# A change to a kernel

A Trainium2 kernel in raw Bass. Each change is traced through the code before it is run; then its result is given, and at the end why.

## The inputs

From the reference program:

~~~python
D_MODEL = 1024
BATCH = 1
SEQ = 256
DEPTH = 1
BRANCH_W = D_MODEL // 2
POOL_WINDOWS = (2, 4, 8, 16)
N_POOL_GROUPS = len(POOL_WINDOWS)
POOL_GROUP_W = BRANCH_W // N_POOL_GROUPS
DILATED_GROUPS = ((128, 1), (512, 4), (2048, 16))
N_ATT_GROUPS = len(DILATED_GROUPS)
HEAD_DIM = 64
HEADS_PER_GROUP = BRANCH_W // HEAD_DIM
N_ATT_HEADS = N_ATT_GROUPS * HEADS_PER_GROUP
QKV_W = N_ATT_HEADS * HEAD_DIM
Q_BLOCK = 128
NUM_BUCKETS = 32
MAX_DISTANCE = 1024
IN_W = 2 * BRANCH_W + 3 * QKV_W + BRANCH_W + 2 * D_MODEL
RMS_EPS = 1e-6
NEG_INF = -1e30
DEPTH_2 = 2
N_MIXERS = 2
N_CONV_LAYERS = (DEPTH_2 + N_MIXERS - 1) // N_MIXERS
N_ATTN_LAYERS = DEPTH_2 // N_MIXERS
CONV_WIDTH = 3
N_HEADS = 16
N_KV_HEADS = 4
HEAD_DIM_2 = D_MODEL // N_HEADS
GROUP = N_HEADS // N_KV_HEADS
WINDOW = 128
BLOCK = 128
NEG_INF_2 = -1e30
N_BUCKETS = 32
MAX_DISTANCE_2 = 128
PEER_HEADS = 8
N_KEYS = 128
N_EXPERTS = N_KEYS * N_KEYS
PEER_TOPK = 16
QUERY_DIM = 256
SUB_DIM = QUERY_DIM // 2
def setup_inputs(seed=0):
    out = dict(first_inputs(seed))
    for name, value in second_inputs(seed + 1).items():
        if name != "x":
            out[name + "_2"] = value
    return out
def setup_inputs(seed=0):
    import zlib
    import numpy as np
    out = dict(_drawn_inputs(seed))
    spreads = {}
    factors = {'b_gate': 8.0,
     'attn_norm_g_2': 8.0,
     'attn_sink_2': 8.0,
     'rel_bias_2': 8.0,
     'ffn_norm_g_2': 8.0,
     'peer_w_q_2': 3.716,
     'peer_subkeys_2': 3.732,
     'peer_u_2': 4.127,
     'peer_v_2': 3.7,
     'final_norm_g_2': 2.873}
    for name, (base, spread) in spreads.items():
        noise = np.random.default_rng([zlib.crc32(name.encode()), seed]).standard_normal(out[name].shape)
        drawn = base * np.exp(spread * noise) if base else spread * noise
        out[name] = __import__('jax').numpy.asarray(drawn.astype(out[name].dtype))
    for name, factor in factors.items():
        out[name] = (out[name] * factor).astype(out[name].dtype)
    return out
~~~

## The kernel

This version passes the check below. Parts that the changes do not touch are left out, as marked.

~~~python
from contextlib import ExitStack
import numpy as np
import concourse.bass as bass
from concourse import mybir
F32 = mybir.dt.float32
U32 = mybir.dt.uint32
ALU = mybir.AluOpType
ACT = mybir.ActivationFunctionType
AX_X = mybir.AxisListType.X
P = 128
SEQ = 256
D = 1024
TILES = SEQ // P
KC = D // P
EPS = 1e-6
MASKED = -1e30
ONE = 1
LOWEST = -3e38
# ... lines 19 to 21 left out
A_IN, A_GATE, Q1, K1, V1, B_GATE, G_LOG = 0, 512, 1024, 2560, 4096, 5632, 6144
GROUPS = ((128, 1), (512, 4), (2048, 16))
NG = len(GROUPS)
HEADS1 = 8
HD = 64
POOL_GROUPS = 4
REL = 512
CLASSES = 4
CLASS = SEQ // CLASSES
# ... lines 31 to 39 left out
EXPERTS = NKEYS * NKEYS
UNITS = PEER_HEADS * TILES
GROUP = 2
RING = 8
RING_GROUPS = RING // GROUP
UNIT_GROUPS = TOPK // GROUP
PF_NORM, PF_CONV, PF_ATT, PF_POOL, PF_BG, PF_CW = 0, 8, 16, 24, 28, 44
# ... lines 47 to 53 stand in the diff
KV_FILL, Q_FILLS, OUT_FILL = (1, 12), ((0, 11), (2, 11)), (1, 13)
MIXER_FILLS = (((0, 7), (1, 7)), ((1, 10), (2, 9)))
PARTS = ((0, 0), (0, 0), (1, 0), (2, 0), (3, 0), (0, 1), (1, 1), (2, 1), (3, 1))
NPARTS = len(PARTS)
PART_SLOTS = {2: (1, 2, 3, 4), 3: (16, 17, 18, 19), 4: (23, 25, 27, 29), 5: (32, 34, 36, 38), 6: (41, 43, 45, 47),
              7: (50, 52, 54, 56), 8: (60, 62, 64, 66)}
QUERY_AT = {n: (part, m) for part, at_groups in PART_SLOTS.items() for m, n in enumerate(at_groups)}
# ... lines 61 to 66 left out
def landed_value(b, use):
    return 16 * sum(FILLS[b][:use + 1])
def done_value(b, use):
    return sum(1 for u in range(use + 1) if (b, u) not in FREED_BY)
def step(norm, tile):
    return NORMS.index((norm, tile)) + 1
# ... lines 73 to 77 left out
def bucket_table():
# ... lines 79 to 81 left out
    for n, (window, dil) in enumerate(GROUPS):
        apart = CLASSES * ((CLASS - 1) - np.arange(2 * CLASS)) if n else rel
# ... lines 84 to 86 left out
def constants():
    c = np.zeros((P, C_ALL), np.float32)
    c[:, C_ID:C_ID + P] = np.eye(P)
# ... lines 90 to 96 left out
def build(nc, A, out):
    with ExitStack() as ctx:
        def sb(name, shape, dt=F32):
            return ctx.enter_context(nc.sbuf_tensor(name, shape, dt))
        def sem(name):
            return ctx.enter_context(nc.semaphore(name))
        bias_rows1 = nc.dram_tensor("bias_rows1", [HEADS1, ROWS1], F32)
        bias_rows2 = nc.dram_tensor("bias_rows2", [HEADS2, REL], F32)
        ps = [ctx.enter_context(nc.psum_tensor(f"ps{i}", [P, 1024], F32)) for i in range(4)]
        psA, psB, psC, psD = ps
        wbuf = sb("wbuf", [P, 3, KC, 512])
        x = sb("x", [P, TILES, D])
        xn = sb("xn", [P, TILES, D])
        hT = sb("hT", [P, KC, SEQ])
        gain_row = sb("gain_row", [P, D])
        pf = sb("pf", [P, PF_ALL])
        const = sb("const", [P, C_ALL])
        rb = sb("rb", [P, 24 + HEADS2])
        sinks = sb("sinks", [P, HEADS2])
        sumsq = sb("sumsq", [P, TILES])
        meansq = sb("meansq", [P, TILES])
        root = sb("root", [P, TILES])
        rinv = sb("rinv", [P, TILES])
        small = sb("small", [P, 64])
        arena = sb("arena", [P, 30720])
        ident = const[:, C_ID:C_ID + P]
        inv_count = const[:, C_INV:C_INV + 4 * SEQ].rearrange("p (g t) -> p g t", g=4)
        iota16 = const[:, C_IOTA:C_IOTA + TOPK]
        def at(first, *shape):
            n = int(np.prod(shape))
            v = arena[:, first:first + n]
            if len(shape) == 2:
                v = v.rearrange("p (a b) -> p a b", a=shape[0])
            elif len(shape) == 3:
                v = v.rearrange("p (a b c) -> p a b c", a=shape[0], b=shape[1])
            return v
        bias1 = at(0, TILES, HEADS1, ATT1)
        hT4 = at(6144, KC, TILES, 3 * CLASS)
        q1 = at(9216, NG, SEQ)
        k1 = at(9984, NG, SEQ)
        v1 = at(10752, TILES, NG * P)
        prob1 = at(11520, 4, ATT1)
        probT1 = at(13056, 4, 3, P)
        att1 = at(15360, TILES, BRANCH)
        bucket = at(16384, ROWS1 + REL)
        row1 = at(18432, ROWS1)
# ... lines 143 to 148 stand in the diff
        win4 = at(18560, 4, SEQ + 2 * PAD)
        win8 = at(19648, 4, SEQ + 2 * PAD)
        pooled = at(20736, 4, SEQ)
        gate_a = at(21760, 4 * SEQ)
        gate_b = at(22784, 4 * SEQ)
        sig_a = at(23808, 4 * SEQ)
        sig_b = at(24832, 4 * SEQ)
# ... lines 156 to 159 left out
        merged = at(2048, KC, SEQ)
# ... lines 161 to 164 left out
        cT = at(7688, KC, SEQ)
# ... lines 166 to 168 left out
        w4 = at(18464, KC, 512)
        scores = at(24320, TILES, 2 * PEER_HEADS, NKEYS)
# ... lines 171 to 189 left out
        wo2 = (at(4112, KC, 512), at(8208, KC, 512))
        w1 = at(24320, KC, 256)
        qT = at(18464, KC, SEQ)
        kT2 = at(20512, 2, SEQ)
        v2 = at(21024, TILES, 256)
# ... lines 195 to 197 left out
        x_loaded = [sem(f"x_loaded{t}") for t in range(TILES)]
        const_loaded = sem("const_loaded")
        ident_loaded = sem("ident_loaded")
        param_loaded = sem("param_loaded")
        sinks_loaded = sem("sinks_loaded")
        rb_cleared = sem("rb_cleared")
        rb_loaded = sem("rb_loaded")
        pads_zero = sem("pads_zero")
        zeros_ready = sem("zeros_ready")
        rows_done = sem("rows_done")
        rows_copied = sem("rows_copied")
        rows_stored = sem("rows_stored")
# ... lines 210 to 215 stand in the diff
        w1_landed = sem("w1_landed")
        gain_loaded = sem("gain_loaded")
        subk_loaded = sem("subk_loaded")
        wpool_loaded = sem("wpool_loaded")
        w_landed = [sem(f"w_landed{b}") for b in range(3)]
        chunk_done = [sem(f"chunk_done{b}") for b in range(3)]
        sumsq_done = sem("sumsq_done")
        xn_done = sem("xn_done")
# ... lines 224 to 228 left out
        q1_copied = sem("q1_copied")
# ... lines 230 to 283 left out
        counts_from_one = [*chunk_done, topk_done]
        def by_class(v):
            return v.rearrange("p g (a r) -> p g r a", r=CLASSES)
        w_in = A["w_in"][0].rearrange("(k p) c -> p k c", p=P)
        def cols(w, first, n):
            return w.rearrange("(k p) c -> p k c", p=P)[:, :, first:first + n]
        TURNED_TO = ((psA, psB), (psC, psD), (psD, psB), (psC, psD), (psA, psB))
# ... lines 291 to 294 left out
        def part_views(layer, part):
# ... lines 296 to 298 left out
            if part < 2 and layer:
                products, keyed = psA[:, 0:512], psA[:, 512:1024]
            else:
                products, keyed = psC[:, buf * 512:(buf + 1) * 512], psD[:, buf * 512:(buf + 1) * 512]
            return (products.rearrange("p (m t) -> p m t", m=4)[:, half], pqT[:, buf, half],
                    keyed.rearrange("p (m n) -> p m n", m=4)[:, half], scores[:, t, 4 * c + half.start:4 * c + half.stop])
        def tile_columns(n, t):
            return TURNED_TO[n][t][:].rearrange("p (c t) -> p c t", c=KC)
# ... lines 307 to 325 stand in the diff
                for b, first in enumerate((Q1, K1, V1)):
                    load_heads(i, b, first)
            def load(b, use, src):
                if (b, use - 1) in FREED_BY:
                    reader, count = FREED_BY[b, use - 1]
                    sp.wait_ge({"queries": queries_done, "q2": q2_done, "kv2": kv2_done}[reader], count)
                else:
                    sp.wait_ge(chunk_done[b], ONE + done_value(b, use - 1))
                sp.dma_start(wbuf[:, b], src).then_inc(w_landed[b], 16)
            load(0, 4, w_in[:, :, A_IN:A_IN + 512])
            load(1, 4, w_in[:, :, A_GATE:A_GATE + 512])
            load(2, 4, w_in[:, :, B_GATE:B_GATE + 512])
            for j in range(2):
                load(0, 5 + j, w_in[:, :, G_LOG + j * 512:G_LOG + (j + 1) * 512])
                load(1, 5 + j, w_in[:, :, G_LOG + D + j * 512:G_LOG + D + (j + 1) * 512])
                sp.wait_ge(chunk_done[2], ONE + 5 + j)
                sp.dma_start(wbuf[:, 2, 0:4], cols(A["w_proj_a"][0], j * 512, 512)).then_inc(w_landed[2], 16)
                sp.dma_start(wbuf[:, 2, 4:8], cols(A["w_proj_b"][0], j * 512, 512)).then_inc(w_landed[2], 16)
            load(0, 7, cols(A["w_out"][0], 0, 512))
            load(1, 7, cols(A["w_out"][0], 512, 512))
            for j in range(2):
                load(0, 8 + j, cols(A["conv_w_in_2"][0], j * 512, 512))
                load(1, 8 + j, cols(A["conv_w_in_2"][0], D + j * 512, 512))
                load(2, 7 + j, cols(A["conv_w_in_2"][0], 2 * D + j * 512, 512))
            load(1, 10, cols(A["conv_w_out_2"][0], 0, 512))
            load(2, 9, cols(A["conv_w_out_2"][0], 512, 512))
            sp.wait_ge(xn_done, step(1, 1))
            sp.dma_start(subk, A["subk"][0].rearrange("p (c n) -> p c n", c=16)).then_inc(subk_loaded, 16)
            sp.dma_start(gain_row[:], A["ffn_norm_g_2"][0].partition_broadcast(P)).then_inc(gain_loaded, 16)
            qkv = A["attn_w_qkv_2"]
            sp.dma_start(w4, cols(A["peer_w_q_2"][0], 3 * 512, 512)).then_inc(w4_landed, 16)
            for c, (b, use) in enumerate(QUERY_FILLS[0]):
                load(b, use, cols(A["peer_w_q_2"][0], c * 512, 512))
# ... lines 359 to 361 left out
            sp.wait_ge(ring_free, RING_GROUPS + UNITS * UNIT_GROUPS)
            for c in range(2):
                sp.dma_start(wo2[c], cols(A["attn_w_o_2"], c * 512, 512)).then_inc(wo2_landed, 16)
            sp.dma_start(bias2[1][:, :, 0:SEQ], bass.AP(bias_rows2, 0, [[1, P], [REL, HEADS2], [1, SEQ]])).then_inc(bias2_loaded[1], 16)
            sp.dma_start(w1, cols(A["peer_w_q_2"][1], 0, 256)).then_inc(w1_landed, 16)
            sp.wait_ge(xn_done, step(3, 1))
            sp.dma_start(gain_row[:], A["ffn_norm_g_2"][1].partition_broadcast(P)).then_inc(gain_loaded, 16)
            sp.wait_ge(keys_done, NPARTS)
            sp.dma_start(subk, A["subk"][1].rearrange("p (c n) -> p c n", c=16)).then_inc(subk_loaded, 16)
            load(*OUT_FILL, cols(A["attn_w_o_2"], 0, 512))
            for c in range(2):
                load(*QUERY_FILLS[1][c], cols(A["peer_w_q_2"][1], c * 512, 512))
            sp.wait_ge(av2_done, 16)
            sp.dma_start(w4, cols(A["attn_w_o_2"], 512, 512)).then_inc(w4_landed, 16)
            load(*QUERY_FILLS[1][2], cols(A["peer_w_q_2"][1], 2 * 512, 512))
            sp.wait_ge(out2_done, 1)
            sp.dma_start(w4, cols(A["peer_w_q_2"][1], 3 * 512, 512)).then_inc(w4_landed, 16)
            sp.wait_ge(xn_done, step(5, 1))
            sp.dma_start(gain_row[:], A["final_norm_g_2"].partition_broadcast(P)).then_inc(gain_loaded, 16)
            for t in range(TILES):
                sp.wait_ge(xn_done, step(6, t))
                sp.dma_start(out[t * P:(t + 1) * P], xn[:, t]).then_inc(out_stored, 16)
            sp.wait_ge(out_stored, 16 * TILES)
        @block.gpsimd
        def _(pool):
# ... lines 387 to 392 stand in the diff
            pool.dma_start(rb[0:32, 24:40], A["rel_bias_2"]).then_inc(rb_loaded, 16)
            pool.dma_start(sinks[:], A["attn_sink_2"][0].partition_broadcast(P)).then_inc(sinks_loaded, 16)
            pool.wait_ge(rows_copied, 2)
            pool.dma_start(bias_rows1.ap(), row1[0:HEADS1, :]).then_inc(rows_stored, 16)
            pool.dma_start(bias_rows2.ap(), row2[0:HEADS2]).then_inc(rows_stored, 16)
            pool.wait_ge(rows_stored, 32)
            for r in range(2):
                half = slice(r * CLASS, (r + 1) * CLASS)
                pool.dma_start(hank0[half], bass.AP(bias_rows1, r, [[CLASSES, CLASS], [ROWS1, HEADS1], [1, REACH]]))\
# ... lines 402 to 409 left out
            pool.dma_start(wpool, A["w_pool"][0].rearrange("g c d -> c g d")).then_inc(wpool_loaded, 16)
            nc.gpsimd.memset(cu[:], 0.0).then_inc(pads_zero, 1)
            def gathers(layer):
                if layer == 0:
                    for b, use in MIXER_FILLS[1]:
                        pool.wait_ge(chunk_done[b], ONE + use + 1)
                else:
                    pool.wait_ge(x_added, 7)
                for unit in range(UNITS * layer, UNITS * (layer + 1)):
                    pool.wait_ge(expert_ready, unit + 1)
                    for g in range(UNIT_GROUPS):
# ... lines 421 to 424 left out
                        for e in range(g * GROUP, (g + 1) * GROUP):
                            pool.indirect_dma_start(ring[:, e % RING], None, A["peer_uv"],
# ... lines 427 to 430 left out
            pool.dma_start(bias2[0][:, :, 0:SEQ], bass.AP(bias_rows2, P, [[1, P], [REL, HEADS2], [1, SEQ]])).then_inc(bias2_loaded[0], 16)
            gathers(1)
        @block.scalar
        def _(act):
            def norm(k, t):
                nc.scalar.activation(xn[:, t], x[:, t], ACT.Square, accum_out=sumsq[:, t:t + 1]).then_inc(sumsq_done, 1)
# ... lines 437 to 464 stand in the diff
                    .then_inc(k1_copied, 1)
                for u in range(4):
                    act.wait_ge(max1_done, 4 * i + u + 1)
                    if i:
                        act.wait_ge(probT1_done, 4 * (i - 1) + u + 1)
                    nc.scalar.activation(prob1[:, u], bank1(u)[:, 0:ATT1], ACT.Exp, bias=small[:, u:u + 1], scale=-1.0,
                                         accum_out=small[:, 4 + u:5 + u]).then_inc(exp1_done, 1)
                act.wait_ge(chunk_done[2], ONE + i + 1)
# ... lines 473 to 475 left out
                halves = psB[:].rearrange("p (t c) -> p t c", t=TILES)
                nc.scalar.activation(v1[lower], halves[lower, :, 0:NG * P], ACT.Copy)
                nc.scalar.activation(v1[upper, :, 0:P], halves[upper, :, 0:P], ACT.Copy)
                nc.scalar.activation(v1[upper, :, P:2 * P], halves[upper, :, 2 * P:3 * P], ACT.Copy)
                nc.scalar.activation(v1[upper, :, 2 * P:3 * P], halves[upper, :, P:2 * P], ACT.Copy).then_inc(v1_copied, 1)
            for n, (b, src, dst) in enumerate(((1, psB, sig_a), (2, psC, sig_b))):
                act.wait_ge(chunk_done[b], ONE + 5)
                nc.scalar.activation(dst, src[:], ACT.Sigmoid).then_inc(sig_done, 1)
            for j in range(2):
                act.wait_ge(merged_done, j) if j else act.wait_ge(gates_done, 2)
                for n, (b, src, dst) in ((1, (1, psB, sig_b)), (0, (0, psA, sig_a))):
                    act.wait_ge(chunk_done[b], ONE + 6 + j)
                    for m in range(4):
                        bias = pf[:, PF_BG + 8 * n + 4 * j + m:PF_BG + 8 * n + 4 * j + m + 1]
                        last = nc.scalar.activation(dst[:, m * SEQ:(m + 1) * SEQ], src[:, m * SEQ:(m + 1) * SEQ],
                                                    ACT.Sigmoid, bias=bias)
                    last.then_inc(merge_sig, 1)
            for t in range(TILES):
                act.wait_ge(x_added, t + 1)
                norm(1, t)
                act.wait_ge(xn_done, step(1, t))
                norm(2, t)
                turned_out(1, t, PF_CONV)
            for j in range(2):
                act.wait_ge(chunk_done[1], ONE + 9 + j)
                if j:
                    act.wait_ge(conv_done, 1)
                nc.scalar.activation(gate_c, (psB, psD)[j][:], ACT.Copy).then_inc(gc_copied, 1)
            def softmax_exp(unit):
                act.wait_ge(topk_done, unit + (ONE + 1))
                nc.scalar.activation(gate_e, sel_v, ACT.Exp, bias=small[:, 8:9], accum_out=small[:, 9:10]).then_inc(gate_exp, 1)
            def queries_out(layer, part):
                q = NPARTS * layer + part
                products, turned, _, _ = part_views(layer, part)
# ... lines 510 to 512 left out
                nc.scalar.activation(turned, products, ACT.Copy).then_inc(pq_copied, 1)
            def scores_out(layer, part):
                q = NPARTS * layer + part
                _, _, keyed, kept = part_views(layer, part)
                act.wait_ge(keys_done, q + 1)
                nc.scalar.activation(kept, keyed, ACT.Copy).then_inc(scores_ready, 1)
            def keys_out(t):
                to = slice(t * P, (t + 1) * P)
                act.wait_ge(kv2_done, 2 * t + 1)
                nc.scalar.activation(kT2[:, :, to], psA[:, 0:2 * P].rearrange("p (c t) -> p c t", c=2), ACT.Copy).then_inc(k2_copied, 1)
            def values_out(t):
                act.wait_ge(kv2_done, 2 * t + 2)
                nc.scalar.activation(v2[:, t], psA[:, 512:768], ACT.Copy).then_inc(v2_copied, 1)
            def peer(layer):
                base = UNITS * layer
                def mix(unit, g):
# ... lines 529 to 535 left out
                    for e in range(e0, e0 + GROUP):
                        last = nc.scalar.activation(coef[:, b, e:e + 1], act_e[:, b, e:e + 1], ACT.Copy, scale=gate[:, b, e:e + 1])
# ... lines 538 to 540 left out
                    for e in range(e0, e0 + GROUP):
                        nc.scalar.activation(diag[:, e % RING], ident, ACT.Copy, scale=coef[:, b, e:e + 1]).then_inc(diag_done, 1)
                for n in range(UNITS * UNIT_GROUPS):
# ... lines 544 to 550 left out
                    if n == NORM_AT:
                        act.wait_ge(x_added, (4, 8)[layer])
                        norm(3 + 2 * layer, 1)
                    if n == TURNED_ACT_AT:
                        turned_out((2, 4)[layer], 1, None)
                    if v == PEER_HEADS and g == 6:
                        act.wait_ge(x_added, (5, 9)[layer])
                        norm((4, 6)[layer], 0)
# ... lines 559 to 563 left out
                if layer == 0:
                    nc.scalar.activation(small[:, 60:61], ident[:, 0:1], ACT.Exp)
                act.wait_ge(x_added, (6, 10)[layer])
                norm((4, 6)[layer], 1)
            act.wait_ge(x_added, 3)
            norm(3, 0)
# ... lines 570 to 579 left out
            def attend(t):
                def copy_probs(n):
# ... lines 582 to 584 left out
                    nc.scalar.activation(probT2[:, n % 2], psD[:, 0:512], ACT.Copy).then_inc(probT2_copied, 1)
                def exp(n, a):
                    at_col = 2 * (n % 4) + a
                    act.wait_ge(max2_done, 2 * n + a + 1)
                    nc.scalar.activation(prob2[:, n % 3, a], prob2[:, n % 3, a], ACT.Exp, scale=-1.0,
                                         bias=small[:, 16 + at_col:17 + at_col],
                                         accum_out=small[:, 24 + at_col:25 + at_col]).then_inc(exp2_done, 1)
# ... lines 592 to 601 left out
            norm(5, 0)
# ... lines 603 to 610 left out
        def _(pe):
            mm = nc.tensor.matmul
            def turn(n, t, src):
                for c in range(KC):
                    last = nc.tensor.transpose(tile_columns(n, t)[:, c], src[:, t, c * P:(c + 1) * P], ident)
                last.then_inc(tile_turned, 1)
# ... lines 617 to 619 left out
            def tile_product(dst, b, m, t):
                for k in range(KC):
                    last = mm(dst[:, m * SEQ + t * P:m * SEQ + (t + 1) * P], wbuf[:, b, k, m * P:(m + 1) * P],
                              hT[:, k, t * P:(t + 1) * P], start=(k == 0), stop=(k == KC - 1))
                return last
            def mixer(n, t, j, src, halves=None):
                b, use = MIXER_FILLS[n][j]
                pe.wait_ge(w_landed[b], landed_value(b, use))
                for k in range(KC):
                    if halves is not None and k in (0, KC // 2):
                        pe.wait_ge(halves, 1 if k == 0 else 2)
                    last = mm(ps[t][:, j * 512:(j + 1) * 512], src[:, k, t * P:(t + 1) * P], wbuf[:, b, k],
                              start=(k == 0), stop=(k == KC - 1))
                if t == 1:
                    last.then_inc(chunk_done[b], 1)
                elif j == 1:
                    last.then_inc(mixer_out, 1)
            def columns(dst, b, use, src=hT, k0=0, k1=KC, count=True):
                pe.wait_ge(w_landed[b], landed_value(b, use))
                for m in range(4):
                    for k in range(k0, k1):
                        last = mm(dst[:, m * SEQ:(m + 1) * SEQ], wbuf[:, b, k, m * P:(m + 1) * P], src[:, k - k0],
# ... lines 642 to 660 stand in the diff
                pe.wait_ge(hT4_done, 1)
                for t in range(TILES):
                    for first, cols_of in ((0, slice(0, 2 * P)), (CLASS, slice(2 * P, 3 * P))):
                        for k in range(KC):
                            last = mm(psB[:, t * 512 + cols_of.start:t * 512 + cols_of.stop], hT4[:, k, t, first:first + P],
                                      wbuf[:, 2, k, cols_of], start=(k == 0), stop=(k == KC - 1))
                last.then_inc(chunk_done[2], 1)
            def scores_of(i, t):
# ... lines 669 to 671 left out
                for a in range(2):
                    rows = slice(HD * a, HD * a + HD)
                    mm(bank1(2 * t + a)[:, 0:SEQ], q1[rows, 0, t * P:(t + 1) * P], k1[rows, 0], start=True, stop=True)
                for r in range(2):
                    for j in range(2):
                        g, own = 1 + (j ^ r), slice((2 * t + r) * CLASS, (2 * t + r + 1) * CLASS)
                        for a in range(2):
                            rows = slice(HD * a, HD * a + HD)
                            last = mm(bank1(2 * t + a)[r * CLASS:(r + 1) * CLASS, SEQ + j * CLASS:SEQ + (j + 1) * CLASS],
                                      q1[rows, g, own], k1[rows, g, own], start=True, stop=True)
                last.then_inc(sc1_done, 2)
            def turn_probs(i, u, turned):
# ... lines 684 to 686 left out
                for m in range(3):
                    last = nc.tensor.transpose(turned[:, (u % 2) * 512 + m * P:(u % 2) * 512 + (m + 1) * P],
                                               prob1[:, u, m * P:(m + 1) * P], ident)
                last.then_inc(probT1_done, 1)
            def times_v(i, u):
                t, a = u // 2, u % 2
                pe.wait_ge(probT1_copied, 4 * i + u + 1)
                out_of = bank1(u)[:, ATT1:ATT1 + HD]
                for kt in range(2):
                    mm(out_of, probT1[:, u, kt], v1[:, kt, a * HD:a * HD + HD], start=(kt == 0), stop=False,
                       skip_group_check=True)
                for r in range(2):
                    last = mm(out_of[r * CLASS:(r + 1) * CLASS], probT1[:, u, 2, r * CLASS:(r + 1) * CLASS],
                              v1[:, t, (1 + r) * P + a * HD:(1 + r) * P + a * HD + HD], start=False, stop=True,
# ... lines 701 to 711 left out
            def bias_rows():
                pe.wait_ge(rb_loaded, 32)
                pe.wait_ge(const_loaded, 32)
                mm(psC[0:HEADS1, 0:REL], rb[0:33, 0:HEADS1], bucket[0:33, 0:REL], start=True, stop=True)
                for n in (1, 2):
                    mm(psC[0:HEADS1, REL + (n - 1) * 2 * CLASS:REL + n * 2 * CLASS], rb[0:33, 8 * n:8 * n + HEADS1],
                       bucket[0:33, REL + (n - 1) * 2 * CLASS:REL + n * 2 * CLASS], start=True, stop=True)
# ... lines 719 to 728 stand in the diff
                if i:
                    attended(i - 1, psA)
                pe.wait_ge(k1_copied, i + 1)
                if i == 0:
                    pe.wait_ge(rows_copied, 2)
                scores_of(i, 0)
# ... lines 735 to 739 left out
            columns(psA, 0, 4)
# ... lines 741 to 746 left out
            for m in range(4):
                for t in range(TILES):
                    last = nc.tensor.transpose(psD[:, m * SEQ + t * P:m * SEQ + (t + 1) * P], att1[:, t, m * P:(m + 1) * P], ident)
# ... lines 750 to 752 left out
            for g in range(POOL_GROUPS):
                last = mm(psA[:, g * SEQ:(g + 1) * SEQ], wpool[:, g], pooled[:, g], start=True, stop=True)
            last.then_inc(mixed_done, 1)
            for j in range(2):
# ... lines 757 to 763 left out
                columns(psA, 0, 5 + j)
# ... lines 765 to 768 left out
                columns(psC, 2, 5 + j, src=yaT, k0=0, k1=4, count=False)
                columns(psD, 2, 5 + j, src=ybT, k0=4, k1=8)
            pe.wait_ge(merge_sig, 4)
            for t in range(TILES):
                for j in range(2):
                    mixer(0, t, j, merged, merged_done if t == 0 else None)
            def conv_columns(b, dst, t, ms):
                pe.wait_ge(w_landed[b], landed_value(b, 8))
                for m in ms:
                    last = tile_product(dst, b, m, t)
                return last
            pe.wait_ge(xn_done, step(2, 0))
            turn(1, 0, xn)
            turned_in(1, 0)
            conv_columns(0, psA, 0, range(4))
            pe.wait_ge(x_added, 2)
            conv_columns(1, psB, 0, range(3))
            pe.wait_ge(xn_done, step(2, 1))
            turn(1, 1, xn)
            conv_columns(1, psB, 0, range(3, 4))
            turned_in(1, 1)
            conv_columns(0, psA, 1, range(4)).then_inc(chunk_done[0], 1)
            conv_columns(1, psB, 1, range(4)).then_inc(chunk_done[1], 1)
            columns(psC, 2, 7)
            columns(psD, 1, 9)
# ... lines 794 to 797 left out
            def query_weights(layer, part):
# ... lines 799 to 802 left out
                if c < 3:
                    b, use = QUERY_FILLS[layer][c]
                    pe.wait_ge(w_landed[b], landed_value(b, use))
                    return wbuf[:, b]
                pe.wait_ge(w4_landed, (16, 48)[layer])
                return w4
            def queries(layer, part, m):
# ... lines 810 to 812 left out
                products, _, _, _ = part_views(layer, part)
# ... lines 814 to 816 left out
                for k in range(KC):
                    last = mm(products[:, m - first], w[:, k, m * P:(m + 1) * P], hT[:, k, t * P:(t + 1) * P],
                              start=(k == 0), stop=(k == KC - 1))
                return last, m == first + count - 1
            def keys(layer, part):
                c, t = PARTS[part]
                q = NPARTS * layer + part
                _, turned, keyed, _ = part_views(layer, part)
# ... lines 825 to 851 left out
            def tile_queries(dst, t, c, j):
                b, use = Q_FILLS[c]
                pe.wait_ge(w_landed[b], landed_value(b, use))
# ... lines 855 to 914 left out
            def peer(layer):
# ... lines 916 to 925 left out
                for n in range(UNITS * UNIT_GROUPS):
# ... lines 927 to 934 left out
                    if layer and OUT_AT <= n < OUT_AT + 8:
                        j, first = (n - OUT_AT) // 4, (n - OUT_AT) % 4 * 2
                        if n == OUT_AT:
                            pe.wait_ge(att2_copied, 16)
                            pe.wait_ge(w_landed[OUT_FILL[0]], landed_value(*OUT_FILL))
# ... lines 940 to 943 left out
                        if first == 6:
                            last.then_inc(out2_done if j else chunk_done[OUT_FILL[0]], 1)
                    if n == TURN_AT:
                        pe.wait_ge(x_added, (4, 8)[layer])
                        pe.wait_ge(xn_done, step(3 + 2 * layer, 1))
# ... lines 949 to 952 left out
                    if layer == 0:
                        if n == TURN2_AT:
                            pe.wait_ge(xn_done, step(4, 0))
                            turn(3, 0, xn)
                        if n == KV2_AT:
                            pe.wait_ge(w_landed[KV_FILL[0]], landed_value(*KV_FILL))
# ... lines 959 to 975 left out
            pe.wait_ge(xn_done, step(3, 0))
            turn(2, 0, xn)
# ... lines 978 to 992 left out
            pe.wait_ge(xn_done, step(4, 1))
            turn(3, 1, xn)
# ... lines 995 to 1003 left out
            for j in range(3):
                tile_queries(psD[:, 0:512], 1, 0, j)
            pe.wait_ge(x_added, 7)
            pe.wait_ge(xn_done, step(5, 0))
            turn(4, 0, xn)
            tile_queries(psD[:, 0:512], 1, 0, 3)
# ... lines 1010 to 1013 left out
            for j in range(4):
                tile_queries(psD[:, 512:1024], 1, 1, j)
# ... lines 1016 to 1025 left out
        def _(dve):
            class Chain:
                first, n = 0, 0
                def link(self, ins):
                    self.n += 1
                    ins.then_inc(dve_step, 1)
                    dve.wait_ge(dve_step, self.first + self.n)
# ... lines 1033 to 1038 left out
            link = chain.link
            def norm(k, t, gains, dst):
                dve.wait_ge(sumsq_done, step(k, t))
                m, y, z = meansq[:, t:t + 1], root[:, t:t + 1], rinv[:, t:t + 1]
                link(nc.vector.tensor_scalar(m, sumsq[:, t:t + 1], 1.0 / D, EPS, ALU.mult, ALU.add))
                link(nc.vector.tensor_scalar(y.bitcast(U32), m.bitcast(U32), 1, None, ALU.logical_shift_right))
                link(nc.vector.tensor_scalar(y.bitcast(U32), y.bitcast(U32), -1.0, GUESS, ALU.mult, ALU.add))
                link(nc.vector.tensor_scalar(y, y, NEWTON[0], None, ALU.mult))
                for n, scaled in enumerate(NEWTON):
# ... lines 1048 to 1053 stand in the diff
                    dve.wait_ge(gain_loaded, 16 * gains)
                    nc.vector.scalar_tensor_tensor(out=dst[:, t], in0=x[:, t], scalar=z, in1=gain_row[:],
                                                   op0=ALU.mult, op1=ALU.mult).then_inc(xn_done, 1)
# ... lines 1057 to 1067 stand in the diff
                    dve.wait_ge(mixer_out, n + 1)
                elif n < 2:
                    for b, use in MIXER_FILLS[n]:
                        dve.wait_ge(chunk_done[b], ONE + use + 1)
                else:
# ... lines 1073 to 1085 stand in the diff
                last = nc.vector.tensor_copy(hT4[:, :, t, P:3 * CLASS], classes[:, :, 2 * t])
            last.then_inc(hT4_done, 1)
            dve.wait_ge(hank0_loaded, 32)
            for t in range(TILES):
                back = by_class(hank0[:, :, 2 * t:2 * t + SEQ][:, :, ::-1])
                nc.vector.tensor_copy(bias1[:, t, :, 0:SEQ].rearrange("p h (r a) -> p h r a", r=CLASSES), back)
            dve.wait_ge(hank4_loaded, 64)
            for t in range(TILES):
                last = nc.vector.tensor_copy(bias1[:, t, :, SEQ:ATT1].rearrange("p h (j a) -> p h j a", j=2), hank4[:, :, :, ::-1])
            link(last)
            def row_max(i, u):
                t, a = u // 2, u % 2
                dve.wait_ge(sc1_done, 4 * i + 2 * t + 2)
                nc.vector.tensor_tensor_reduce(out=bank1(u)[:, 0:ATT1], in0=bank1(u)[:, 0:ATT1], in1=bias1[:, t, 2 * i + a],
                                               scale=-1.0, scalar=-LOWEST, op0=ALU.add, op1=ALU.min,
# ... lines 1101 to 1107 left out
            def output(i, u):
                t, a = u // 2, u % 2
                link(nc.vector.reciprocal(small[:, 10 + u:11 + u], small[:, 4 + u:5 + u]))
                dve.wait_ge(av1_done, 4 * i + u + 1)
                nc.vector.tensor_scalar(att1[:, t, i * P + a * HD:i * P + a * HD + HD], bank1(u)[:, ATT1:ATT1 + HD],
                                        small[:, 10 + u:11 + u], None, ALU.mult).then_inc(att1_done, 1)
# ... lines 1114 to 1122 left out
            for i in range(PAIRS1):
                if i:
                    attended(i - 1, psA)
# ... lines 1126 to 1130 left out
            dve.wait_ge(chunk_done[0], ONE + 5)
            link(nc.vector.tensor_copy(uT[:, :, PAD:PAD + SEQ], psA[:].rearrange("p (g t) -> p g t", g=4)))
            def window(dst, src, g, lo, hi, shift):
                left = 1 if shift == 0 else shift
                link(nc.vector.tensor_tensor(dst[:, g:4, PAD + lo:PAD + hi], src[:, g:4, PAD + lo - left:PAD + hi - left],
                                             src[:, g:4, PAD + lo + shift:PAD + hi + shift], ALU.add))
# ... lines 1137 to 1141 left out
            for g in range(4):
                last = nc.vector.tensor_tensor(pooled[:, g], sums[g][:, g, PAD:PAD + SEQ], inv_count[:, g], ALU.mult)
            link(last)
            nc.vector.tensor_tensor(pooled[:], pooled[:], uT[:, :, PAD:PAD + SEQ], ALU.subtract).then_inc(pooled_done, 1)
            dve.wait_ge(sig_done, 1)
            nc.vector.tensor_tensor(gate_a, psB[:], sig_a, ALU.mult).then_inc(gates_done, 1)
            dve.wait_ge(sig_done, 2)
            nc.vector.tensor_tensor(gate_b, psC[:], sig_b, ALU.mult).then_inc(gates_done, 1)
            dve.wait_ge(gates_done, 2)
            dve.wait_ge(att1_turned, 1)
            nc.vector.tensor_tensor(ybT.rearrange("p m (a q) -> p m a q", q=CLASSES),
                                    psD[:].rearrange("p (m q a) -> p m a q", m=4, q=CLASSES),
                                    gate_b.rearrange("p (m a q) -> p m a q", m=4, q=CLASSES), ALU.mult).then_inc(yb_done, 1)
            dve.wait_ge(mixed_done, 1)
            for g in range(POOL_GROUPS):
                last = nc.vector.scalar_tensor_tensor(out=yaT[:, g], in0=psA[:, g * SEQ:(g + 1) * SEQ],
                                                      scalar=pf[:, PF_POOL + g:PF_POOL + g + 1],
                                                      in1=gate_a[:, g * SEQ:(g + 1) * SEQ], op0=ALU.mult, op1=ALU.mult)
            last.then_inc(ya_done, 1)
            for j in range(2):
                dve.wait_ge(merge_sig, 2 * j + 2)
                dve.wait_ge(chunk_done[2], ONE + 6 + j)
                nc.vector.tensor_tensor(prod_a, psC[:], sig_a, ALU.mult)
                link(nc.vector.tensor_tensor(prod_b, psD[:], sig_b, ALU.mult))
# ... lines 1166 to 1168 left out
            for t in range(TILES):
                residual(0, t)
                norm(1, t, 1, x)
                dve.wait_ge(xn_done, step(1, t))
                norm(2, t, None, xn)
                turned_out(1, t, PF_CONV)
            dve.wait_ge(pads_zero, 2)
            for j in range(2):
                dve.wait_ge(gc_copied, j + 1)
                dve.wait_ge(chunk_done[2], ONE + 8 + j)
                link(nc.vector.tensor_tensor(cu[:, :, 1:1 + SEQ], psC[:].rearrange("p (m t) -> p m t", m=4),
# ... lines 1180 to 1189 left out
                dve.wait_ge(chunk_done[0], ONE + 9 + j)
# ... lines 1191 to 1193 left out
            def peer(layer, attend=None):
# ... lines 1195 to 1222 left out
                def topk_pairs():
                    top16(lambda p, r: sel_v[:, 8 * r:8 * r + 8], lambda p, r: sel_p[:, 8 * r:8 * r + 8], lambda p: cand, 1)
                    nc.vector.tensor_scalar(small[:, 8:9], sel_v[:, 0:1], -1.0, None, ALU.mult).then_inc(topk_done, 1)
# ... lines 1226 to 1243 left out
                def gates(v):
# ... lines 1245 to 1247 left out
                    nc.vector.tensor_scalar(gate[:, unit % 2], gate_e, small[:, 14:15], None, ALU.mult).then_inc(gate_ready, 1)
# ... lines 1249 to 1320 left out
            def attend(t):
                def row_max(n, a):
                    p, at_col = n % 8, 2 * (n % 4) + a
# ... lines 1324 to 1339 left out
                def heads_out(n):
                    dve.wait_ge(av2_done, n + 1)
                    nc.vector.tensor_copy(hT[:, n % 8, t * P:(t + 1) * P], psD[:, 512:512 + P][:, ::-1]).then_inc(att2_copied, 1)
# ... lines 1343 to 1365 left out
def kernel(**inputs):
    import concourse.bacc as bacc
    from concourse.bass_utils import run_bass_kernel_spmd
    def raw(name):
# ... lines 1370 to 1392 left out
~~~

## The check

Each version is built for the chip and then run in the instruction-level simulator with its race detector on. The run must end, and the outputs must be finite and agree with the reference within bounds. A version can fail by a data race, a semaphore race, a deadlock, NaN or inf, wrong values, a read of memory that it has not written, or a refusal by the build. The simulator fills memory that was never written with NaN and refuses most reads of bytes that still belong to an earlier tile.

## Change 1, to the kernel above

~~~diff
--- before.py
+++ after.py
@@ -47,7 +47,7 @@
 PF_ALL = 68
 C_ID, C_INV, C_IOTA = 0, 128, 1152
 C_ALL = 1168
-FILLS = ([3] * 4 + [1] * 9, [3] * 4 + [1] * 11, [3] * 4 + [1] + [2] * 2 + [1] * 6)
+FILLS = ([0] + [3] * 3 + [1] * 9, [3] * 4 + [1] * 11, [3] * 4 + [1] + [2] * 2 + [1] * 6)
 QUERY_FILLS = (((0, 10), (1, 11), (2, 10)), ((0, 12), (2, 12), (1, 14)))
 FREED_BY = {(0, 10): ("queries", 6), (1, 11): ("queries", 7), (2, 10): ("queries", 8),
             (0, 11): ("q2", 3), (2, 11): ("q2", 4), (1, 12): ("kv2", 4)}
@@ -143,6 +143,10 @@
         row2 = at(19968, REL)
         hank0 = at(20480, HEADS1, REACH)
         hank4 = at(22544, HEADS1, 2, CLASS)
+        raw = at(23568, KC, SEQ)
+        row_diag = at(25616, TILES, P)
+        ones = at(25872, P)
+        root_row = at(26000, SEQ)
         PAD = 8
         uT = at(16384, 4, SEQ + 2 * PAD)
         win2 = at(17472, 4, SEQ + 2 * PAD)
@@ -210,6 +214,10 @@
         hank0_loaded = sem("hank0_loaded")
         hank4_loaded = sem("hank4_loaded")
         hT4_done = sem("hT4_done")
+        ones_ready = sem("ones_ready")
+        roots_spread = sem("roots_spread")
+        hT_scaled = sem("hT_scaled")
+        first_landed = [sem(f"first_landed{g}") for g in range(NG)]
         bias2_loaded = [sem(f"bias2_loaded{t}") for t in range(TILES)]
         w4_landed = sem("w4_landed")
         wo2_landed = sem("wo2_landed")
@@ -307,19 +315,18 @@
         block = ctx.enter_context(nc.Block())
         @block.sync
         def _(sp):
-            sp.dma_start(x[:, 0], A["x"][0, 0:P]).then_inc(x_loaded[0], 16)
-            sp.dma_start(const[:, C_ID:C_ID + P], A["const"][:, C_ID:C_ID + P]).then_inc(ident_loaded, 16)
-            sp.dma_start(x[:, 1], A["x"][0, P:2 * P]).then_inc(x_loaded[1], 16)
-            sp.dma_start(pf[:], A["pf"]).then_inc(param_loaded, 16)
+            for t in range(TILES):
+                sp.dma_start(x[:, t], A["x"][0, t * P:(t + 1) * P]).then_inc(x_loaded[t], 16)
             def load_heads(i, b, first):
                 sp.wait_ge(chunk_done[b], ONE + i)
                 for g in range(NG):
                     at_col = i * P + first + g * 512
-                    sp.dma_start(wbuf[:, b, :, g * P:(g + 1) * P], w_in[:, :, at_col:at_col + P]).then_inc(w_landed[b], 16)
+                    to = first_landed[g] if i == 0 and b == 0 else w_landed[b]
+                    sp.dma_start(wbuf[:, b, :, g * P:(g + 1) * P], w_in[:, :, at_col:at_col + P]).then_inc(to, 16)
             load_heads(0, 0, Q1)
+            load_heads(0, 1, K1)
+            sp.dma_start(bucket[0:33], A["bucket"]).then_inc(const_loaded, 16)
             sp.dma_start(const[:, C_INV:C_ALL], A["const"][:, C_INV:C_ALL]).then_inc(const_loaded, 16)
-            sp.dma_start(bucket[0:33], A["bucket"]).then_inc(const_loaded, 16)
-            load_heads(0, 1, K1)
             load_heads(0, 2, V1)
             sp.dma_start(gain_row[:], A["final_gain"].partition_broadcast(P)).then_inc(gain_loaded, 16)
             for i in range(1, PAIRS1):
@@ -387,6 +394,8 @@
             for s in counts_from_one:
                 pool.sem_inc(s, ONE)
             pool.sem_inc(ring_free, RING_GROUPS)
+            pool.dma_start(const[:, C_ID:C_ID + P], A["const"][:, C_ID:C_ID + P]).then_inc(ident_loaded, 16)
+            pool.dma_start(pf[:], A["pf"]).then_inc(param_loaded, 16)
             nc.gpsimd.memset(rb[:], MASKED).then_inc(rb_cleared, 1)
             pool.wait_ge(rb_cleared, 1)
             pool.dma_start(rb[0:32, 0:24], A["rel_bias"]).then_inc(rb_loaded, 16)
@@ -437,28 +446,30 @@
             def turned_out(n, t, gain):
                 act.wait_ge(tile_turned, 2 * n + t + 1)
                 src, to = tile_columns(n, t), slice(t * P, (t + 1) * P)
+                into = hT if n else raw
                 if gain is None:
-                    last = nc.scalar.activation(hT[:, 0:4, to], src[:, 0:4], ACT.Copy)
+                    last = nc.scalar.activation(into[:, 0:4, to], src[:, 0:4], ACT.Copy)
                 else:
                     for c in range(4):
-                        last = nc.scalar.activation(hT[:, c, to], src[:, c], ACT.Copy, scale=pf[:, gain + c:gain + c + 1])
+                        last = nc.scalar.activation(into[:, c, to], src[:, c], ACT.Copy, scale=pf[:, gain + c:gain + c + 1])
                 last.then_inc(tile_turned_act, 1)
-            for t in range(TILES):
-                act.wait_ge(x_loaded[t], 16)
-                norm(0, t)
+            act.wait_ge(x_loaded[0], 16)
+            norm(0, 0)
             act.wait_ge(param_loaded, 16)
             for t in range(TILES):
                 turned_out(0, t, PF_NORM)
+            act.wait_ge(x_loaded[1], 16)
+            norm(0, 1)
             act.wait_ge(rows_done, 1)
             nc.scalar.activation(row1[0:HEADS1, :], psC[0:HEADS1, 0:ROWS1], ACT.Copy).then_inc(rows_copied, 1)
             nc.scalar.activation(row2[0:HEADS2], psD[0:HEADS2, 0:REL], ACT.Copy).then_inc(rows_copied, 1)
             for i in range(PAIRS1):
-                act.wait_ge(chunk_done[0], ONE + i + 1)
                 if i:
+                    act.wait_ge(chunk_done[0], ONE + i + 1)
                     act.wait_ge(sc1_done, 4 * i)
-                nc.scalar.activation(q1.rearrange("p g (r a) -> p g r a", r=CLASSES),
-                                     by_class(psA[:, 0:NG * SEQ].rearrange("p (g t) -> p g t", g=NG)), ACT.Copy,
-                                     scale=HD ** -0.5).then_inc(q1_copied, 1)
+                    nc.scalar.activation(q1.rearrange("p g (r a) -> p g r a", r=CLASSES),
+                                         by_class(psA[:, 0:NG * SEQ].rearrange("p (g t) -> p g t", g=NG)), ACT.Copy,
+                                         scale=HD ** -0.5).then_inc(q1_copied, 1)
                 act.wait_ge(chunk_done[1], ONE + i + 1)
                 nc.scalar.activation(k1.rearrange("p g (r a) -> p g r a", r=CLASSES),
                                      by_class(psB[:, 0:NG * SEQ].rearrange("p (g t) -> p g t", g=NG)), ACT.Copy)\
@@ -642,19 +653,34 @@
                                   start=(k == k0), stop=(k == k1 - 1))
                 if count:
                     last.then_inc(chunk_done[b], 1)
+            pe.wait_ge(ones_ready, 1)
+            for _ in range(16):
+                mm(psD[:, 0:P], ones, ones, start=True, stop=True)
             pe.wait_ge(ident_loaded, 16)
             for t in range(TILES):
-                pe.wait_ge(xn_done, step(0, t))
-                turn(0, t, xn)
+                pe.wait_ge(x_loaded[t], 16)
+                turn(0, t, x)
             for t in range(TILES):
                 turned_in(0, t)
             def project(dst, b, i):
-                pe.wait_ge(w_landed[b], i * 48 + 48)
+                pe.wait_ge(w_landed[b], landed_value(b, i))
                 for g in range(NG):
                     for k in range(KC):
                         last = mm(dst[:, g * SEQ:(g + 1) * SEQ], wbuf[:, b, k, g * P:(g + 1) * P], hT[:, k],
                                   start=(k == 0), stop=(k == KC - 1))
                 last.then_inc(chunk_done[b], 1)
+            def first_queries():
+                for g in range(NG):
+                    pe.wait_ge(first_landed[g], 16)
+                    for k in range(KC):
+                        last = mm(psA[:, g * SEQ:(g + 1) * SEQ], wbuf[:, 0, k, g * P:(g + 1) * P], raw[:, k],
+                                  start=(k == 0), stop=(k == KC - 1))
+                    if g == 1:
+                        pe.wait_ge(xn_done, step(0, 1))
+                        for t in range(TILES):
+                            spread = mm(psD[:, 512 + t * P:512 + (t + 1) * P], ones, row_diag[:, t], start=True, stop=True)
+                        spread.then_inc(roots_spread, 1)
+                last.then_inc(chunk_done[0], 1)
             def project_values(i):
                 pe.wait_ge(w_landed[2], i * 48 + 48)
                 pe.wait_ge(k1_copied, i + 1)
@@ -719,10 +745,12 @@
                 mm(psD[0:HEADS2, 0:REL], rb[0:33, 24:24 + HEADS2], bucket[0:33, ROWS1:ROWS1 + REL], start=True, stop=True)\
                     .then_inc(rows_done, 1)
             for i in range(PAIRS1):
-                project(psA, 0, i)
                 if i == 0:
+                    first_queries()
                     bias_rows()
-                if i:
+                    pe.wait_ge(hT_scaled, 1)
+                else:
+                    project(psA, 0, i)
                     pe.wait_ge(v1_copied, i)
                 project(psB, 1, i)
                 pe.wait_ge(q1_copied, i + 1)
@@ -1048,6 +1076,9 @@
                     to = z if n == len(NEWTON) - 1 else y
                     link(nc.vector.scalar_tensor_tensor(out=z, in0=y, scalar=m, in1=y, op0=ALU.mult, op1=ALU.mult))
                     link(nc.vector.scalar_tensor_tensor(out=to, in0=z, scalar=-3.0 * scaled * scaled, in1=y, op0=ALU.add, op1=ALU.mult))
+                if dst is None:
+                    nc.vector.tensor_scalar(row_diag[:, t], ident, z, None, ALU.mult).then_inc(xn_done, 1)
+                    return
                 if gains is None:
                     nc.vector.tensor_scalar(dst[:, t], x[:, t], z, None, ALU.mult).then_inc(xn_done, 1)
                 else:
@@ -1057,11 +1088,12 @@
             def turned_out(n, t, gain):
                 dve.wait_ge(tile_turned, 2 * n + t + 1)
                 src, to = tile_columns(n, t), slice(t * P, (t + 1) * P)
+                into = hT if n else raw
                 if gain is None:
-                    last = nc.vector.tensor_copy(hT[:, 4:8, to], src[:, 4:8])
+                    last = nc.vector.tensor_copy(into[:, 4:8, to], src[:, 4:8])
                 else:
                     for c in range(4, 8):
-                        last = nc.vector.tensor_scalar(hT[:, c, to], src[:, c], pf[:, gain + c:gain + c + 1], None, ALU.mult)
+                        last = nc.vector.tensor_scalar(into[:, c, to], src[:, c], pf[:, gain + c:gain + c + 1], None, ALU.mult)
                 last.then_inc(tile_turned_dve, 1)
             def residual(n, t):
                 if t == 0:
@@ -1073,13 +1105,26 @@
                     dve.wait_ge(chunk_done[OUT_FILL[0]], ONE + done_value(*OUT_FILL))
                     dve.wait_ge(out2_done, 1)
                 nc.vector.tensor_tensor(x[:, t], ps[t][:], x[:, t], ALU.add).then_inc(x_added, 1)
-            for t in range(TILES):
-                norm(0, t, None, xn)
+            nc.vector.memset(ones, 1.0).then_inc(ones_ready, 1)
             dve.wait_ge(param_loaded, 16)
             for t in range(TILES):
                 turned_out(0, t, PF_NORM)
+            dve.wait_ge(ident_loaded, 16)
+            for t in range(TILES):
+                norm(0, t, None, None)
             dve.wait_ge(tile_turned_act, 2)
             dve.wait_ge(tile_turned_dve, 2)
+            dve.wait_ge(roots_spread, 1)
+            link(nc.vector.tensor_copy(root_row, psD[:, 512:512 + SEQ]))
+            nc.vector.tensor_tensor(hT[:], raw, root_row.unsqueeze(1).to_broadcast([P, KC, SEQ]), ALU.mult).then_inc(hT_scaled, 1)
+            dve.wait_ge(chunk_done[0], ONE + 1)
+            for g in range(NG):
+                last = nc.vector.scalar_tensor_tensor(out=q1[:, g].rearrange("p (r a) -> p r a", r=CLASSES),
+                                                      in0=psA[:, g * SEQ:(g + 1) * SEQ].rearrange("p (a r) -> p r a", r=CLASSES),
+                                                      scalar=HD ** -0.5, in1=root_row.rearrange("p (a r) -> p r a", r=CLASSES),
+                                                      op0=ALU.mult, op1=ALU.mult)
+            last.then_inc(q1_copied, 1)
+            dve.wait_ge(hT_scaled, 1)
             classes = by_class(hT)
             for t in range(TILES):
                 nc.vector.tensor_copy(hT4[:, :, t, 0:P].rearrange("p k (r a) -> p k r a", r=2), classes[:, :, 2 * t:2 * t + 2])
~~~

### Trace

1. Hunks in order.
- `FILLS[0]` use 0 changes from 3 to 0; this touches `landed_value(0, …)`.
- New arena views: `raw` 23568..25616, `row_diag` ..25872, `ones` ..26000, `root_row` 26000..26256.
- New semaphores: `ones_ready`, `roots_spread`, `hT_scaled`, `first_landed[0..2]`.
- SP: the two x loads go first, the fill-0 Q loads increment `first_landed[g]`, K moves ahead of `bucket` and the constants.
- Pool queue: takes over the `ident` and `pf` loads.
- ACT: `turned_out(0, …)` writes `raw`, `norm(0,1)` moves after it, and the i=0 copy of q1 goes away.
- PE: 16 warm-up products into psD[:, 0:128], transposes of `x` instead of `xn`, `first_queries`, and a wait on `hT_scaled`.
- DVE: `row_diag` replaces xn for norm 0; `ones`, `root_row`, scaled `hT` and the first q1 are written there.

2. Fill counts. Is any wait on `w_landed[0]` off by 48? Fill 0 puts nothing on it. `load_heads(1, 0, Q1)` takes the `else` side of `to = first_landed[g] if i == 0 and b == 0 else w_landed[b]`, so three DMAs bring 48. `landed_value(0,1)` = 16*(0+3) = 48, use 3 gives 144, use 4 gives 160; all match. `project` now reads `landed_value(b, i)`, and for b=1, i=0 that is 48. `project_values` keeps `i * 48 + 48` on `w_landed[2]`, whose list is unchanged. `done_value` only counts uses and `FREED_BY`, so it is untouched. Each `first_landed[g]` has one DMA and a wait for the full 16.

3. Reuse of `wbuf[:, 0]`. `load_heads(1, 0, …)` waits `chunk_done[0] >= 2`. The pool gives 1 and the last product of `first_queries` the other, after all three `first_landed` waits. Ordered.

4. Arena at the start. `hank4` is 22544 + 8*2*64 = 23568, so `raw` begins exactly at its end. `bucket`, `row1`, `row2` and `hank0` lie lower. `sig_a` (23808..24832) and `sig_b` (..25856) overlap `raw` and `row_diag`, but they are written after `chunk_done[b] >= ONE + 5`. PE reaches that only after its `hT_scaled` wait, which covers DVE's read of `raw`, and after its own reads. Does `wpool` or another early Pool write lie at 25856 or above? Lines 156 to 159, 161 to 164, 166 to 168 and 402 to 409 are left out. Printed lines place the `wpool` load after `rows_stored`, which follows `rows_done` and therefore the PE reads of `ones` and `row_diag`. Only `root_row` could still be live; the printed views over it, `scores` and `w1`, are written much later.

5. Start of PE. `ones` is memset whole by DVE, then `ones_ready`. Sixteen complete groups (`start=True, stop=True`) write psD bank 0. Later `bias_rows` overwrites psD[0:HEADS2, 0:REL] with a start, after them on PE, and only that part is copied. `turn(0, t, x)` waits `ident_loaded` and `x_loaded[t]`. Targets are psA for tile 0 and psB for tile 1. ACT reads chunks 0..3 (bank 0) and DVE 4..7 (bank 1), so no bank is shared at once.

6. Is psA overwritten before it has been turned out? `turned_in(0, t)` precedes `first_queries`; its body is left out, but it is the gate that stood before the old `project(psA, 0, 0)`, and both `tile_turned_act` and `tile_turned_dve` are still incremented once per tile. The same gate covers PE's reading of `raw` where it read `hT` before.

7. Norm 0. ACT: `norm(0,0)` gives `sumsq_done` 1, two `turned_out`, `norm(0,1)` gives 2. DVE: both `turned_out`, `ident_loaded`, then norm. z comes through `link`, whose wait precedes `nc.vector.tensor_scalar(row_diag[:, t], ident, z, …)`. `xn_done` becomes 1, then 2, as before. The Square output in xn is overwritten only by ACT's later Square of norm 1, after `act.wait_ge(x_added, t + 1)`, which DVE raises behind its waits on `sumsq_done`; norm 0's xn has no remaining reader.

8. Does PE's wait inside `first_queries` close a cycle? After g=1 it needs `xn_done` 2, hence ACT `norm(0,1)`, hence `x_loaded[1]`, `param_loaded` and the two turns, all before this point on PE. ACT's `rows_done` wait comes after `norm(0,1)`. DVE needs nothing later from PE. `pf` and `ident` are issued by Pool before its first wait. No cycle. `bias_rows` needs `const_loaded` 32: SP issues bucket and constants after K, whose wait is `chunk_done[1] >= 1`, supplied by Pool. Then PE waits `hT_scaled`, which DVE reaches after `roots_spread` alone. PE waits `q1_copied >= 1`; DVE reaches that after `chunk_done[0] >= 2`, already given by `first_queries`. Closed.

9. PSUM banks. The spread writes psD columns 512..767, bank 1. DVE reads it after `roots_spread` while PE may be on psA, psC or psD bank 0: different banks. The two spread groups are complete singles at disjoint columns, so the second start, clearing `has_written` bits but not data as the Trainium skill's PSUM page states, harms nothing. The open psA groups are in other banks. DVE reads psA for q1 while PE fills psB. Scores, which reuse later banks, follow `q1_copied`, hence the psD read.

10. Who overwrites psA next? `project(psA, 0, 1)` comes after PE's `q1_copied >= 1`. ACT's q1 write for i=1 waits `chunk_done[0] >= 3` and `sc1_done >= 4`, both after PE has seen DVE's increment. So the two incrementing engines on `q1_copied` are ordered and value 2 cannot be met early. The three DVE writes of q1 carry one increment, on the last of an in-order engine.

11. Values. `ones.T @ row_diag[:, t]` gives rinv[j] on every row, at token t*128+j. `raw` is x transposed times gain; times `root_row` it equals the old `hT` up to rounding. For q1, scaling by token commutes with the contraction over k. in0 and in1 are both viewed `(a r) -> r a`, and out `(r a) -> r a`, matching `by_class`. `HD ** -0.5` is applied once. K and V use the scaled `hT`; V through `hT4`, whose copy follows `dve.wait_ge(hT_scaled, 1)`.

12. DVE self-order: `root_row` is linked before its readers; `raw` is covered by the waits on `tile_turned_act` 2 and `tile_turned_dve` 2. Operands: `scalar_tensor_tensor` has one PSUM tensor and one SBUF, as the PSUM page allows; `raw` times a zero-step broadcast has both inputs in SBUF, starting at partition 0. Shapes are [P,8,256] and [P,4,64]. The broadcast is a legal pattern with a step within the partition. Matmul operands are fp32 in SBUF with 128 or 256 columns.

13. Other moved reads. `inv_count` and `iota16` are read far later, behind PE's `const_loaded` wait. `x` is next written in `residual`, after PE's turns and ACT's squares. Later `turned_out(n>0)` picks `hT`. No later wait uses `xn_done` 1 or 2.

14. Weighing. No fault appears in printed lines. The riskiest new access is DVE's q1 write with `root_row`, closed by `dve.wait_ge(chunk_done[0], ONE + 1)` before and `pe.wait_ge(q1_copied, i + 1)` after. The residue is an unseen arena view over 26000..26256 written early. A pass is expected.

Verdict before the run: it passes the check (chance of passing: 87 in 100).

### Result

The version passed the check. It also gave the right result on a Trainium2 chip.

## Why change 1 passed

A near version failed with a semaphore race:

~~~text
SemaphoreRace: PE (I-5140) waits for semaphore $127 w_landed0 >= 16, which can be met by SP (I-55) (incremented it to 16) and also by SP (I-57) (incremented it to 48): on hardware the wait may pass after either.
~~~

From that version to this one:

~~~diff
--- before.py
+++ after.py
@@ -48,5 +48,5 @@
 C_ID, C_INV, C_IOTA = 0, 128, 1152
 C_ALL = 1168
-FILLS = ([3] * 4 + [1] * 9, [3] * 4 + [1] * 11, [3] * 4 + [1] + [2] * 2 + [1] * 6)
+FILLS = ([0] + [3] * 3 + [1] * 9, [3] * 4 + [1] * 11, [3] * 4 + [1] + [2] * 2 + [1] * 6)
 QUERY_FILLS = (((0, 10), (1, 11), (2, 10)), ((0, 12), (2, 12), (1, 14)))
 FREED_BY = {(0, 10): ("queries", 6), (1, 11): ("queries", 7), (2, 10): ("queries", 8),
@@ -218,4 +218,5 @@
         roots_spread = sem("roots_spread")
         hT_scaled = sem("hT_scaled")
+        first_landed = [sem(f"first_landed{g}") for g in range(NG)]
         bias2_loaded = [sem(f"bias2_loaded{t}") for t in range(TILES)]
         w4_landed = sem("w4_landed")
@@ -321,5 +322,6 @@
                 for g in range(NG):
                     at_col = i * P + first + g * 512
-                    sp.dma_start(wbuf[:, b, :, g * P:(g + 1) * P], w_in[:, :, at_col:at_col + P]).then_inc(w_landed[b], 16)
+                    to = first_landed[g] if i == 0 and b == 0 else w_landed[b]
+                    sp.dma_start(wbuf[:, b, :, g * P:(g + 1) * P], w_in[:, :, at_col:at_col + P]).then_inc(to, 16)
             load_heads(0, 0, Q1)
             load_heads(0, 1, K1)
@@ -662,5 +664,5 @@
                 turned_in(0, t)
             def project(dst, b, i):
-                pe.wait_ge(w_landed[b], i * 48 + 48)
+                pe.wait_ge(w_landed[b], landed_value(b, i))
                 for g in range(NG):
                     for k in range(KC):
@@ -670,5 +672,5 @@
             def first_queries():
                 for g in range(NG):
-                    pe.wait_ge(w_landed[0], 16 * (g + 1))
+                    pe.wait_ge(first_landed[g], 16)
                     for k in range(KC):
                         last = mm(psA[:, g * SEQ:(g + 1) * SEQ], wbuf[:, 0, k, g * P:(g + 1) * P], raw[:, k],
~~~

The change starts the first Q product group by group, as each third of fill 0 lands, so partial arrival has to be told apart. The near version did this on one shared counter: three DMAs each added 16 to `w_landed[0]`, and PE waited `pe.wait_ge(w_landed[0], 16 * (g + 1))`. The message names that pair of increments for the wait at 16: SP's I-55 and also I-57, which brought it to 48. The rule comes from the message and from the Trainium skill's DMA page: transfers in flight that share a semaphore can fill each other's count, because each engine posts its own +1 and completion is not in issue order. A value of 16 therefore does not say that group 0 has landed.

This version gives each DMA its own counter, `to = first_landed[g] if i == 0 and b == 0 else w_landed[b]`, and PE waits `pe.wait_ge(first_landed[g], 16)`, the full count of the only DMA on it. The 48 that left `w_landed[0]` is taken out of `FILLS` by the leading 0, and `project` waits `landed_value(b, i)`: 48 for b=0, i=1, where the old `i * 48 + 48` would ask for 96. The next loads on buffer 0 wait for `chunk_done[0]`, which follows all three products.

The trace in hindsight. The forecast was right. Step 2 decided it: one DMA per `first_landed[g]`, a wait for the full 16, and 48, 144 and 160 on `w_landed[0]`, which recount correctly. It did not name the shared-counter hazard that this split removes. Step 13 is false in "No later wait uses `xn_done` 1 or 2": `first_queries` itself has `pe.wait_ge(xn_done, step(0, 1))`, a wait for 2, as step 8 had said. Step 9 is false in "The open psA groups": the spread products are issued after the g=1 group has ended with `stop=(k == KC - 1)` and before the g=2 group starts, so no psA group is open then. Steps 4 and 6 rested in part on left-out lines, the arena views and the body of `turned_in`. The pass, on the simulator and with a right result on the chip, leaves no sign of an early writer over `root_row`.

To carry over. When a change lets a consumer start on part of a fill loaded by several DMAs in flight, check that each part has its own semaphore waited to its full 16, and that every later cumulative wait on the old semaphore drops by what was moved off it.
